# A change to a kernel

A Trainium2 kernel in Tile. Each change is traced through the code before it is run; then its result is given, and at the end why.

## The inputs

From the reference program:

~~~python
D_MODEL = 1024
BATCH = 1
SEQ = 1024
DEPTH = 1
CHUNK = 64
Q_BLOCK = 128
EPS = 1e-6
ATTN_HEADS = 16
HEAD_DIM = 64
Q_RANK = 256
KV_RANK = 128
IDX_HEADS = 16
IDX_DIM = 64
TOPK_MAX = 256
NUM_BUCKETS = 32
MAX_DISTANCE = 128
D_INNER = 2 * D_MODEL
SSD_HEADDIM = 64
SSD_HEADS = D_INNER // SSD_HEADDIM
SSD_GROUPS = 8
D_STATE = 128
CONV_W = 4
CONV_DIM = D_INNER + 2 * SSD_GROUPS * D_STATE
D_FF = -(-8 * D_MODEL // (3 * 256)) * 256
IN_SIZES = [Q_RANK, KV_RANK, IDX_DIM, IDX_HEADS, D_INNER, CONV_DIM, SSD_HEADS, D_MODEL, D_MODEL]
IN_COLS = int(sum(IN_SIZES))
IN_SPLITS = [int(v) for v in np.cumsum(IN_SIZES)[:-1]]
kernel_name = "hybrid_dsa_ssd_gated_block"
~~~

The reference program's inputs, by name, type and shape:

~~~text
x: float32 [1, 1024, 1024]
c: float32 [1, 1024]
positions: int32 [1, 1024]
ada_w: float32 [1024, 6144]
ada_b: float32 [6144]
pre_norm_mix: float32 [1024]
post_norm_mix: float32 [1024]
pre_norm_ffn: float32 [1024]
post_norm_ffn: float32 [1024]
w_in: float32 [1024, 8688]
q_norm: float32 [256]
kv_norm: float32 [128]
w_uq: float32 [256, 2048]
w_uv: float32 [16, 128, 64]
rel_bias: float32 [32, 16]
w_qidx: float32 [256, 1024]
kidx_norm: float32 [64]
conv_w: float32 [4, 4096]
conv_b: float32 [4096]
dt_bias: float32 [32]
a_log: float32 [32]
d_skip: float32 [32]
ssd_norm: float32 [2048]
w_o_attn: float32 [1024, 1024]
w_o_ssd: float32 [2048, 1024]
w_out: float32 [1024, 1024]
w_ffn_in: float32 [1024, 5632]
w_ffn_out: float32 [2816, 1024]
~~~

## The kernel

This version passes the check below. Parts that the changes do not touch are left out, as marked.

~~~python
import math
from contextlib import ExitStack, contextmanager
from itertools import zip_longest
import numpy as np
import concourse.bass as bass
import concourse.tile as tile
from concourse import mybir
F32 = mybir.dt.float32
F32R = mybir.dt.float32r
BF = mybir.dt.bfloat16
AF = mybir.ActivationFunctionType
OP = mybir.AluOpType
AX = mybir.AxisListType
P = 128
D = 1024
L = 1024
KT = D // P
NT = L // P
EPS = 1e-6
Q_RANK, KV_RANK, HEADS, HD = 256, 128, 16, 64
TOPK = 256
D_INNER, SSD_HEADS, GROUPS = 2048, 32, 8
D_FF = 2816
FT = D_FF // P
NEG = -1e30
BIGGEST = float(np.finfo(np.float32).max)
LOWEST = -BIGGEST
# ... lines 28 to 34 stand in the diff
EARLY = 20
KEPT = 2
POA_BOTH = 5
AT_IN_Q = 4
WARM = 8
Y_IN_Q = range(8, 12)
SK = 8
COLS = {}
_n = 0
for _name, _w in (("ada_b", 48), ("pre_mix", 8), ("post_mix", 8), ("pre_ffn", 8), ("post_ffn", 8),
                  ("q_norm", 2), ("kv_norm", 1), ("kidx_norm", 1), ("conv_b", 32), ("cw0", 32),
                  ("cw1", 32), ("cw2", 32), ("cw3", 32), ("ssd_norm", 16), ("c", 8)):
    COLS[_name] = (_n, _w)
    _n += _w
NVEC = _n
TC = dict(schedule_with_timeline_sim=True)
class Arena:
    def __init__(self, ctx, tc, tag, slots, cols):
        self.pool = ctx.enter_context(tc.tile_pool(name="arena" + tag, bufs=slots))
        self.slots, self.tag, self.cols = slots, tag, cols
    def __call__(self, name, shape=None, dt=F32):
        return self.pool.tile(list(shape or (P, self.cols)), dt, name=name, tag=self.tag, bufs=self.slots)
def build(tc, a, dbg=None, stop=99, slots=None):
    nc = tc.nc
    V, S, G, T, SP = nc.vector, nc.scalar, nc.gpsimd, nc.tensor, nc.sync
    ctx = ExitStack()
    n_slots = dict(H=32, Q=26, R=8, EV=9, raw=4, hi=3, lo=3)
    n_slots.update(slots or {})
    con = ctx.enter_context(tc.tile_pool(name="con", bufs=1))
    sm = ctx.enter_context(tc.tile_pool(name="sm", bufs=2))
    wp = ctx.enter_context(tc.tile_pool(name="wp", bufs=2))
    vp = ctx.enter_context(tc.tile_pool(name="vp", bufs=1))
    H_ = Arena(ctx, tc, "H", n_slots["H"], 512)
    Q = Arena(ctx, tc, "Q", n_slots["Q"], 512)
    R = Arena(ctx, tc, "R", n_slots["R"], 1024)
    EV = Arena(ctx, tc, "EV", n_slots["EV"], 512)
    pd = ctx.enter_context(tc.tile_pool(name="pd", bufs=3, space=bass.MemoryType.PSUM))
    ps = ctx.enter_context(tc.tile_pool(name="ps", bufs=5, space=bass.MemoryType.PSUM))
    dr = ctx.enter_context(tc.tile_pool(name="dr", bufs=1, space=bass.MemoryType.DRAM))
    def bank_d(name):
        return pd.tile([P, 512], F32, name=name, tag="d", bufs=3)
    def bank(name):
        return ps.tile([P, 512], F32, name=name, tag="s", bufs=5)
    def f(x):
        return x.bitcast(F32)
    def half(b):
        return slice(512 * b, 512 * b + 512)
    BS = (0, 1)
    ALL = slice(0, 512)
    P3 = ((0, 0), (0, 1), (1, 0))
    def dump(key, ap, idx=None):
        if dbg is not None and key in dbg:
            d = dbg[key] if idx is None else dbg[key][idx]
            SP.dma_start(d, ap)
    ends = {}
    @contextmanager
    def in_order(*engines, behind=False):
        traced = nc.cur_bb.bb.instructions
        n = len(traced)
        last = traced[-1]
        yield
        n = next(k for k in reversed(range(len(traced))) if traced[k] is last) + 1
        prev = dict(ends) if behind else {}
        for i in traced[n:]:
            if i.engine in engines:
                if i.engine in prev:
                    tc.add_manual_dep(i, prev[i.engine], mybir.DependencyInfo(
                        mybir.DependencyClass.NoSync, mybir.DependencyReason.DATA), reason="in_order")
                prev[i.engine] = i.name
        ends.update(prev)
    barrier = {}
    def behind(ins):
        i = ins.ins
        if i.engine in barrier:
            tc.add_manual_dep(i, barrier[i.engine], mybir.DependencyInfo(
                mybir.DependencyClass.NoSync, mybir.DependencyReason.DATA), reason="behind")
        return i.name
    class Stream:
        def __init__(self, tag, width, raw_bufs, hi_bufs, lo_bufs, ahead):
            self.q, self.used, self.tiles, self.ahead = [], 0, [], ahead
# ... lines 115 to 123 left out
        def load(self):
            src, kt = self.q[len(self.tiles)]
# ... lines 126 to 129 left out
            self.lo = behind(self.eng[len(self.tiles) % len(self.eng)].tensor_tensor(lo[:, :kt], raw[:, :kt], f(hi[:, :kt]), op=OP.subtract))
            self.tiles.append((hi, lo))
        def next(self):
            self.used += 1
            while len(self.tiles) < min(self.used - 1 + self.ahead, len(self.q)):
                self.load()
            return self.tiles[self.used - 1]
    W = Stream("w", 4, n_slots["raw"], n_slots["hi"], n_slots["lo"], n_slots["hi"] - 1)
    def small_weights(src, after=None):
# ... lines 139 to 154 left out
        o, _ = COLS[name]
# ... lines 156 to 205 left out
    def wpieces(ks, n=4):
        return [(W.next(), 0, ks[i:i + n]) for i in range(0, len(ks), n)]
# ... lines 208 to 259 left out
        return con.tile([P, 1024], F32, name="steady", tag="steady")
# ... lines 261 to 265 left out
    def ada_slow(j):
        at = col("ada_b", j)
        for h in range(2):
            t = wp.tile([P, 4, P], F32, name="adaw", tag="adaw", bufs=2).rearrange("p k m -> p (k m)")
# ... lines 270 to 272 left out
            last = next(i for i in reversed(nc.cur_bb.bb.instructions) if i.engine == mybir.EngineType.DVE)
# ... lines 274 to 280 left out
    def x_load(b, after):
        for k in range(KT):
# ... lines 283 to 286 left out
            after = nc.cur_bb.bb.instructions[-1].name
# ... lines 288 to 441 left out
        for _ in range(8):
# ... lines 443 to 447 left out
        t = vp.tile([P, NT, P], F32R, name="vt", bufs=1).rearrange("p (i k) n -> p i (k n)", i=2)
        yield t[:, 0], t[:, 1]
        for _ in range(5):
            yield Q("th", dt=F32R), Q("tl", dt=F32R)
    XC = {n: [] for n in ("1", "2", "3", "4")}
    for n, k0, b in (("11", 0, 0), ("21", 4, 0), ("22", 4, 1)):
        XC[n] = [(Hs[k0 + j][0][b], Hs[k0 + j][1][b]) for j in range(4)]
    dm1 = con.tile([P, 4], F32, name="dm1")
    V.tensor_tensor(dm1, mod[:, 4:8], mod[:, 0:4], op=OP.subtract)
    RAWS = [("w0", n_slots["raw"])] * 4 + [("uraw", 1), ("uh", 1), ("ul", 1)] + [("adaw", 2)] * 2
    raw_n = [0]
    def raw_tile(name):
        tag, bufs = RAWS[raw_n[0] % len(RAWS)]
        raw_n[0] += 1
        return wp.tile([P, 4, P], F32, name=name, tag=tag, bufs=bufs)
    def raw_load(name, ch, h):
        r = raw_tile(name)
        behind(SP.dma_start(r, a["w_in"][ch][:, 4 * h:4 * h + 4]))
        return r
    def pair_parts(src):
        hi = wp.tile([P, 4, P], F32R, name="phi", tag="w1", bufs=n_slots["hi"])
        lo = wp.tile([P, 4, P], F32R, name="plo", tag="w2", bufs=n_slots["lo"])
        behind(S.activation(hi, src, AF.Copy))
        behind(G.tensor_tensor(lo, src, f(hi), op=OP.subtract))
        return hi, lo
    def pair_product(p, w, x, start):
        for i in range(4):
            for k, (wi, xi) in enumerate(P3):
                T.matmul(p, w[wi][:, i], XC[x][i][xi], start=start and i == 0 and k == 0, stop=i == 3 and k == 2,
                         skip_group_check=True)
    def gate_pair(c0, d0, c1, d1):
        def store(t, dst, src=None):
            S.activation(t, t if src is None else src, AF.Silu)
            SP.dma_start(dst, t)
        a11, a12, w11 = ahead_w or (raw_load("a11", c0, 0), raw_load("a12", c0, 1), None)
        ahead_w.clear()
        a21, a22 = raw_load("a21", c1, 0), raw_load("a22", c1, 1)
        p, g0 = bank("p0"), EV("cg")
        pair_product(p, w11 or pair_parts(a11), "11", True)
        S.activation(g0, p, AF.Copy)
        yield
        s1, s2 = raw_tile("s1"), raw_tile("s2")
        G.tensor_tensor(s1, a21, a22, op=OP.add)
        G.tensor_tensor(s2, s1, a11, op=OP.subtract)
        p2 = bank_d("p2")
        pair_product(p2, pair_parts(a12), "21", True)
        V.tensor_tensor(g0, p2, g0, op=OP.add)
        store(g0, d0[:, half(0)])
        yield
        g1 = EV("cg")
        pair_product(p, pair_parts(s2), "2", False)
        S.activation(g1, p, AF.Copy)
        yield
        p5, u1 = bank("p5"), EV("cu")
        pair_product(p5, pair_parts(s1), "1", True)
        S.activation(u1, p5, AF.Copy)
        G.tensor_tensor(a21, a11, a21, op=OP.subtract)
        yield
        pair_product(p, pair_parts(a21), "3", False)
        V.tensor_tensor(u1, p, u1, op=OP.add)
        store(u1, d1[:, half(1)])
        G.tensor_tensor(a12, a12, s2, op=OP.subtract)
        yield
        pair_product(p5, pair_parts(a12), "22", False)
        V.tensor_tensor(g1, p5, g1, op=OP.add)
        store(g1, d0[:, half(1)])
        yield
        pair_product(p, pair_parts(a22), "4", False)
        store(EV("cu"), d1[:, half(0)], p)
        yield
    tiles = [(1 + t, d_z[t]) for t in range(2 * PAIRS)]
    ahead_w = [raw_load("a11", tiles[0][0], 0), raw_load("a12", tiles[0][0], 1)]
    ahead_w.append(pair_parts(ahead_w[0]))
    homes = t_homes()
    for j in range(4):
        x11, x12, x21, x22 = X0[j][0], X0[j][1], X0[4 + j][0], X0[4 + j][1]
        m4 = mod[:, 4 + j:5 + j]
        n_ins = len(nc.cur_bb.bb.instructions)
        V.tensor_tensor(x11, x12, x11, op=OP.subtract)
        V.scalar_tensor_tensor(x12, x22, dm1[:, j:j + 1], x12, op0=OP.add, op1=OP.subtract)
        V.scalar_tensor_tensor(x22, x22, m4, x11, op0=OP.add, op1=OP.subtract)
        V.scalar_tensor_tensor(x21, x21, m4, x22, op0=OP.add, op1=OP.subtract)
        for n, x in (("2", x22), ("1", x11), ("3", x12), ("4", x21)):
# ... lines 531 to 537 stand in the diff
    def wide(c, other=bank_d):
        W.plan(col_tile(a["w_in"][c]))
        p = [(other if b else bank_d)("pw") for b in BS]
        dense([(p[b], b, ALL) for b in BS], wpieces(ks8), Hs)
        return p
    def conv(ch, dst, other=bank_d):
        p = wide(17 + ch, other)
        ts = [EV("cv") for b in BS]
        for b in BS:
            S.activation(ts[b], p[b], AF.Identity, bias=col("conv_b", ch), scale=col("cw3", ch))
        for s, nm_ in ((1, "cw2"), (2, "cw1"), (3, "cw0")):
            w = col(nm_, ch)
            V.scalar_tensor_tensor(ts[0][:, s:], p[0][:, :512 - s], w, ts[0][:, s:], op0=OP.mult, op1=OP.add)
            V.scalar_tensor_tensor(ts[1][:, :s], p[0][:, 512 - s:], w, ts[1][:, :s], op0=OP.mult, op1=OP.add)
            V.scalar_tensor_tensor(ts[1][:, s:], p[1][:, :512 - s], w, ts[1][:, s:], op0=OP.mult, op1=OP.add)
        return [(ts[b], dst[:, half(b)]) for b in BS]
    def conv_out(outs):
        for t, dst in outs:
            S.activation(t, t, AF.Silu)
            SP.dma_start(dst, t)
    kept = steady()
    widx = kept[:, 896:1024].rearrange("p (t h) -> p t h", t=NT)
    xd = kept[:, 512:768].rearrange("p (t h) -> p t h", t=NT)
    def latents():
        rs = {}
        def squares(t, b, rows=P):
            sq = EV("sq")
            S.activation(sq[0:rows], lat[t][b][0:rows], AF.Square)
            return sq
        yield
        yield
        yield
        sums = [[squares(t, b) for t in range(2)] for b in BS]
        for b in BS:
            V.tensor_tensor(sums[b][0], sums[b][0], sums[b][1], op=OP.add)
        yield
        yield
        for b in BS:
            rs[b] = rstd([sums[b][0]], Q_RANK)
        yield
        yield
        for b in BS:
            pr = rspread(rs[b])
            for t in range(2):
                raw = lat[t][b]
                V.scalar_tensor_tensor(raw, raw, col("q_norm", t), pr, op0=OP.mult, op1=OP.mult)
                QN[t][0][b], QN[t][1][b] = split(Q, raw, "qn", lo_eng=G)
                dump("qn", raw, (t, slice(None), half(b)))
            yield
        sums = [squares(3, b, 64) for b in BS]
        yield
        yield
        for b in BS:
            rs[b] = rstd([sums[b]], 64, rows=64)
        sums = [squares(2, b) for b in BS]
        yield
        yield
        for b in BS:
            rs[2 + b] = rstd([sums[b]], KV_RANK)
            pr = rspread(rs[b])
            kn = EV("kn")
            V.scalar_tensor_tensor(kn[0:64], misc[b][0:64], col("kidx_norm")[0:64], pr[0:64], op0=OP.mult, op1=OP.mult)
            hi, lo = Q("ksh", dt=F32R), Q("ksl", dt=F32R)
            for o in (0, 64):
                S.activation(hi[o:o + 64], kn[0:64], AF.Copy)
                V.tensor_tensor(lo[o:o + 64], kn[0:64], f(hi[0:64]), op=OP.subtract)
            KS[0][b], KS[1][b] = hi, lo
            dump("kn", kn[0:64], (slice(None), half(b)))
            yield
        for b in BS:
            pt = bank("pmt")
            for t in range(4):
                T.transpose(pt[:, t * P:(t + 1) * P], misc[b][:, t * P:(t + 1) * P], ident)
            pt3 = pt.rearrange("p (t c) -> p t c", t=4)
            V.tensor_scalar(widx[:, 4 * b:4 * b + 4], pt3[:, :, 96:112], 1.0 / 32.0, None, op0=OP.mult)
            V.tensor_tensor(xd[:, 4 * b:4 * b + 4], pt3[:, :, 64:96], dtb[:, None, :].to_broadcast([P, 4, 32]), op=OP.add)
            yield
            kv, pr = lat[2][b], rspread(rs[2 + b])
            V.scalar_tensor_tensor(kv, kv, col("kv_norm"), pr, op0=OP.mult, op1=OP.mult)
            yield
# ... lines 618 to 627 stand in the diff
                kept[:, 512:768].rearrange("p (t h) -> p t h", t=NT), kept[:, 768:896].rearrange("p (c h) -> p c h", c=NCH))
    dt, acum, decay, cdec = consts(kept)
    def tied(ins, last):
        tc.add_manual_dep(ins.ins, last[ins.ins.engine], mybir.DependencyInfo(
            mybir.DependencyClass.NoSync, mybir.DependencyReason.DATA), reason="behind")
    def dt_part():
        tmp = [wp.tile([P, 4, P], F32, name="dt_tmp", tag="adaw", bufs=2).rearrange("p (i t) (u h) -> p i (t u) h", i=2, h=32)
               for _ in range(2)]
        e, q, pl, dA = (x[:, i] for x in tmp for i in range(2))
        last = {}
        for i in nc.cur_bb.bb.instructions:
            last[i.engine] = i.name
        S.activation(e, xd, AF.Abs)
        i = S.activation(e, e, AF.Exp, scale=-1.0).ins.name
        nA = con.tile([P, 32], F32, name="nA")
        tc.add_manual_dep(S.activation(nA, alb, AF.Exp).ins, i, mybir.DependencyInfo(
            mybir.DependencyClass.NoSync, mybir.DependencyReason.DATA), reason="behind")
        tied(V.tensor_scalar(q, e, 2.0, None, op0=OP.add), last)
        V.reciprocal(q, q)
        V.tensor_tensor(q, e, q, op=OP.mult)
        V.tensor_tensor(e, q, q, op=OP.mult)
        V.tensor_scalar(pl, e, 1.0 / 17.0, None, op0=OP.mult)
        for m in (15, 13, 11, 9, 7, 5, 3):
            V.scalar_tensor_tensor(pl, pl, 1.0 / m, e, op0=OP.add, op1=OP.mult)
        V.scalar_tensor_tensor(pl, pl, 1.0, q, op0=OP.add, op1=OP.mult)
        V.tensor_scalar(pl, pl, 2.0, None, op0=OP.mult)
        V.scalar_tensor_tensor(dt, xd, 0.0, pl, op0=OP.max, op1=OP.add)
        V.scalar_tensor_tensor(dA, dt, -1.0, nA[:, None, :].to_broadcast([P, NT, 32]), op0=OP.mult, op1=OP.mult)
        yield
        pc = bank("pcum")
        pcv = pc[:, 0:256].rearrange("p (c t h) -> p c t h", c=NCH, t=2)
        dAv = dA.rearrange("p (c t) h -> p c t h", t=2)
        T.matmul(pc[:, 0:256], tri, dA.rearrange("p t h -> p (t h)"), start=True, stop=False)
        T.matmul(pcv[:, :, 1, :], ones, dAv[:, :, 0, :], start=False, stop=True)
        ptot = bank("ptot")
        T.matmul(ptot[:, 0:128], ones, dAv[:, :, 0, :], start=True, stop=False)
        T.matmul(ptot[:, 0:128], ones, dAv[:, :, 1, :], start=False, stop=True)
        V.tensor_copy(acum.rearrange("p t h -> p (t h)"), pc[:, 0:256])
        tot = e[:, 0:NCH, :]
        V.tensor_copy(tot.rearrange("p c h -> p (c h)"), ptot[:, 0:128])
        V.tensor_tensor(decay.rearrange("p (c t) h -> p c t h", t=2), tot[:, :, None, :].to_broadcast([P, NCH, 2, 32]),
                        acum.rearrange("p (c t) h -> p c t h", t=2), op=OP.subtract)
        S.activation(decay, decay, AF.Exp)
        S.activation(cdec, tot, AF.Exp)
        yield
        for b in BS:
            pa = bank("pacT")
            for t in range(4):
                T.transpose(pa[0:32, t * P:(t + 1) * P], acum[:, 4 * b + t, :], ident)
            for dst, fn in ((d_ac, AF.Copy), (d_ea, AF.Exp)):
                t = EV("acT")[0:32]
                S.activation(t, pa[0:32], fn)
                S.dma_start(dst[2 * b:2 * b + 2].rearrange("c h l -> h c l"), t.rearrange("h (c l) -> h c l", c=2))
        dump("dt", dt)
        dump("acum", acum)
        S.dma_start(d_kept, kept[:, 0:896])
    if stop <= 1:
        ctx.close()
        return
    QT0 = 2
    acc = {i: (Q if i < 4 else R)(f"acc{i}") for i in range(QT0, NT)}
    wq = [None]
    def index_queries(c):
        if c % 2 == 0:
            wq[0] = small_weights(a["w_qidx"][c // 2])
        pq = [bank("pqi") for b in BS]
        dense([(pq[0][:, 256:512], 0, slice(256, 512)), (pq[1], 1, ALL)], [(wq[0], 2 * (c % 2), [0, 1])], QN)
        qss = []
        for hh in range(2):
            o, oo = 64 * hh, 64 - 64 * hh
            qs = []
            for b in BS:
                t = Q("qs", dt=F32R)
                cl = slice(256, 512) if b == 0 else ALL
                pv = pq[b][o:o + 64, cl]
                S.activation(t[o:o + 64, cl], pv, AF.Copy)
                V.tensor_tensor(t[oo:oo + 64, cl], pv, f(t[o:o + 64, cl]), op=OP.subtract)
                qs.append(t)
            qss.append(qs)
        return qss
# ... lines 708 to 731 left out
    class Ranked:
        def __init__(self, tiles, eng):
            self.tiles, self.eng = tiles, eng
            self.n = [(i + 1) * P for i in tiles]
            for name in ("c", "ce", "cand", "cnt", "kk", "ks", "sg", "tm"):
                setattr(self, name, sm.tile([P, len(tiles)], F32, name=name + "_", tag=name + eng, bufs=1))
# ... lines 738 to 740 left out
        def rows(self):
            return [(x, acc[i][:, 0:self.n[x]]) for x, i in enumerate(self.tiles)]
        def count(self, op, at, eng):
            for x, y in self.rows():
                a_ = at if isinstance(at, float) else at[:, x:x + 1]
                o, jk = self.cnt[:, x:x + 1], self.junk[:, 0:self.n[x]]
                if eng == "v" or (eng == "sv" and x):
                    if eng == "sv":
                        jk = self.late[:, 0:self.n[x]]
                    V.tensor_scalar(jk, y, a_, 0.0, op0=op, op1=OP.add, accum_out=o)
                else:
                    S.activation(jk, y, AF.Sign, scale=-1.0, bias=a_, accum_out=o)
        def take(self, eng):
            self.count(OP.is_ge, self.cand, eng)
            E, tm = self.small, self.tm
            by_sign = {"v": 0, "sv": 1, "s": len(self.tiles)}[eng]
            if by_sign < len(self.tiles):
# ... lines 758 to 762 left out
        def start(self):
            for (x, y), i in zip(self.rows(), self.tiles):
                V.memset(y[0:64, self.n[x] - 64:self.n[x]], LOWEST)
                dump("iscore", y, (i, slice(None), slice(0, self.n[x])))
            self.count(OP.is_ge, 0.0, "v")
# ... lines 768 to 798 left out
        def mark(self):
            for x, y in self.rows():
                V.tensor_scalar(y, y, self.c[:, x:x + 1], self.sg[:, x:x + 1], op0=OP.subtract, op1=OP.mult)
            self.count(OP.is_gt, 0.0, "v")
            V.tensor_scalar(self.tm, self.cnt, -1.0, float(TOPK), op0=OP.mult, op1=OP.add)
            for x, d in self.rows():
# ... lines 805 to 809 left out
                V.tensor_scalar(MK[self.tiles[x]], run, 1.0, -NEG, op0=OP.subtract, op1=OP.mult)
# ... lines 811 to 847 left out
    for _ in zip_longest(*(g.bits() for g in groups)):
# ... lines 849 to 963 left out
    def weave(x, nx, y, ny, z=iter(()), nz=0, lead=1):
        i = j = k = 0
        while i < nx or j < ny:
            if j >= ny or (i < nx and i * ny <= j * nx * lead):
                next(x, None)
                i += 1
            else:
                next(y, None)
                j += 1
            while k < nz and k * (nx + ny) < nz * (i + j):
                next(z, None)
# ... lines 975 to 984 left out
    def attention(steps, beside, fill, nf):
        ahead = biases(*steps[0])
        for n, s_ in enumerate(steps + [None]):
# ... lines 988 to 991 left out
                    vt = vp.tile([P, NT, P], F32, name="vt", bufs=1)
                    SP.dma_start(vt, d_v[hp])
                    att["w"] = small_weights(a["w_uq"][hp], rows[1]), vt
                uq, vt = att["w"]
                PR = {}
                nms, ahead = ahead, biases(*steps[n + 1]) if n + 1 < len(steps) else None
                nxt = att_scores(u, uq, nms, PR)
            prev = att.get("prev")
            out, turns = (att_out(*prev), 2 * prev[1] + 2) if prev else (iter(()), 0)
            order = [nxt]
            for i in range(4):
                order += [out] * (-(-(i + 1) * turns // 4) - order.count(out)) + [nxt]
            order.append(out)
            k = 0
            for i, g in enumerate(order):
                next(g, None)
                if n and i in (2, 5, 8):
                    next(slow, None)
                while k < nf[n] and k * len(order) < nf[n] * (i + 1):
                    next(fill, None)
                    k += 1
            if s_ is not None:
                att["prev"] = (hp, u, vt, PR)
            beside()
    rows, turn_ = [], [0]
    slow = (x for j in range(16, 48) for x in ada_slow(j))
    def ada_next():
        turn_[0] += 1
        if turn_[0] > 4:
            next(sums, None)
    def gate(c, dst, fn, scale=1.0, other=bank):
        p = wide(c, other)
        for b in BS:
            t = EV("g")
            S.activation(t, p[b], fn, scale=scale)
            SP.dma_start(dst[:, half(b)], t)
    KH = FT // 2
    d_t = dr.tile([4, 4, P, KH, P], F32, name="d_t")
    units = iter([(c, k0) for c in range(4) for k0 in (0, 4, 8)])
    sum_bufs = [wp.tile([P, 4, P], F32, name="adaw", tag="adaw", bufs=2) for _ in range(2)]
    both = vp.tile([P, NT, P], F32, name="vt", bufs=1)
    sum_bufs += [both[:, 0:4], both[:, 4:8]]
    def weight_sums(c, k0):
        n = min(4, KH - k0)
        b11, b12, b21, b22 = (x[:, 0:n] for x in sum_bufs)
        for x, t, o in ((b11, c, 0), (b12, 4 + c, 0), (b22, 4 + c, KH), (b21, c, KH)):
            tc.add_manual_dep(SP.dma_start(x, a["w_ffn_out"][t][:, o + k0:o + k0 + n]).ins, W.issue, mybir.DependencyInfo(
                mybir.DependencyClass.NoSync, mybir.DependencyReason.DATA), reason="behind")
        G.tensor_tensor(b11, b12, b11, op=OP.subtract)
        G.tensor_tensor(b12, b22, b12, op=OP.subtract)
        G.tensor_tensor(b22, b22, b11, op=OP.subtract)
        G.tensor_tensor(b21, b22, b21, op=OP.subtract)
        for i, x in enumerate((b11, b22, b12, b21)):
            SP.dma_start(d_t[i, c][:, k0:k0 + n], x)
    def ssd_sums():
        for c in range(4):
            for k0 in (0, 4):
                x, y, z = (EV("wsum", (P, 4, P)) for _ in range(3))
                def load(d, t, o):
                    tc.add_manual_dep(SP.dma_start(d, a["w_o_ssd"][t][:, o + k0:o + k0 + 4]).ins, ada_after[0], mybir.DependencyInfo(
                        mybir.DependencyClass.NoSync, mybir.DependencyReason.DATA), reason="behind")
                def store(i, d):
                    SP.dma_start(d_s[i, c][:, k0:k0 + 4], d)
                load(x, c, 0)
                load(y, 4 + c, 0)
                load(z, 4 + c, SK)
                yield
                G.tensor_tensor(x, y, x, op=OP.subtract)
                store(0, x)
                yield
                G.tensor_tensor(y, z, y, op=OP.subtract)
                store(2, y)
                yield
                G.tensor_tensor(z, x, z, op=OP.subtract)
                store(1, z)
                load(x, c, SK)
                yield
                G.tensor_tensor(x, x, z, op=OP.add)
                store(3, x)
    sums = ssd_sums()
# ... lines 1072 to 1078 stand in the diff
        W.plan(col_tile(a["w_in"][17 + ch]))
        w = wpieces(ks8)
        ends = sm.tile([P, 3], F32, name="ends")
        def tap(t, p, b, s, nm_):
            c = col(nm_, ch)
            V.scalar_tensor_tensor(t[:, s:], p[:, :512 - s], c, t[:, s:], op0=OP.mult, op1=OP.add)
            if b:
                V.scalar_tensor_tensor(t[:, :s], ends[:, 3 - s:], c, t[:, :s], op0=OP.mult, op1=OP.add)
        def first(t, p, b):
            S.activation(t, p, AF.Identity, bias=col("conv_b", ch), scale=col("cw3", ch))
            if b == 0:
                V.tensor_copy(ends, p[:, 509:512])
            tap(t, p, b, 1, "cw2")
        def others(t, p, b):
            tap(t, p, b, 2, "cw1")
            tap(t, p, b, 3, "cw0")
        def end(t, p, b):
            th = EV("th")
            S.activation(th, t, AF.Tanh)
            V.scalar_tensor_tensor(t, th, 1.0, t, op0=OP.add, op1=OP.mult)
            SP.dma_start(dst[:, half(b)], t)
        for b in BS:
            p, t = bank_d("pw"), EV("cv")
            for _ in dense_steps(p, b, w, Hs):
                if pend:
                    pend.pop(0)()
                yield
            pend.extend(lambda f_=f_, t=t, p=p, b=b: f_(t, p, b) for f_ in (first, others, end))
            pend.pop(0)()
            yield
    def gate_steps(c, dst):
        W.plan(col_tile(a["w_in"][c]))
        w = wpieces(ks8)
        for b in BS:
            p = bank_d("pw")
            yield from dense_steps(p, b, w, Hs)
            t = EV("g")
            S.activation(t, p, AF.Tanh, scale=0.5)
            SP.dma_start(dst[:, half(b)], t)
            yield
    def woven():
        for kind in WOVEN:
            if kind == "a":
                t = next(n_a)
                yield from gate_steps(49 + t, d_sga[t])
            else:
                tiles = group_tiles(next(n_x))
                for t in tiles:
                    yield from conv_steps(*t)
    n_x, n_z, n_a = iter(range(5, GROUPS)), iter(range(2 * PAIRS, 16)), iter(range(8))
    for kind in FILL:
        if kind == "x":
            conv_tile(next(convs))
        elif kind == "z":
            t = next(n_z)
            if t in (8, 10, 12):
                if t == 8:
                    dts = dt_part()
                next(dts, None)
            gate(1 + t, d_z[t], AF.Silu)
            if t == 9:
                ada_after = [W.issue]
            if t == 12:
                rows.append(ada_rows())
        else:
            t = next(n_a)
            gate(49 + t, d_sga[t], AF.Tanh, 0.5)
    rows.append(W.issue)
    halved = col("conv_b", 0, 5 * 32)
    V.tensor_scalar(halved, halved, 0.5, None, op0=OP.mult)
    units = [(hp, u) for hp in range(8) for u in U_ORDER]
    fill = woven()
    with in_order(mybir.EngineType.PE):
        attention(units, ada_next, fill, [2, 2, 4, 4] * 8 + [0])
        for _ in fill:
            pass
        while pend:
            pend.pop(0)()
    for _ in range(39):
        ada_next()
    for _ in slow:
# ... lines 1160 to 1227 left out
            zy = vp.tile([P, NT, P], F32, name="vt", bufs=1).rearrange("p k m -> p (k m)") if (4 * g + c) % 3 == 0 else R("zy")
# ... lines 1229 to 1309 left out
    def beside():
# ... lines 1311 to 1354 left out
        def two_tiles(src, ts):
            W.plan(col_tile(src[ts[0]]) + col_tile(src[ts[1]])[:1])
            return [wpieces(ks8), [(W.next(), 0, ks8[:4]), (small_weights(src[ts[1]][:, 4:8]), 0, ks8[4:])]]
# ... lines 1358 to 1388 left out
    with in_order(mybir.EngineType.PE):
        prev = done = None
        for n, s_ in enumerate([(c, g) for g in range(GROUPS) for c in range(NCH)] + [None]):
# ... lines 1392 to 1394 left out
            for _ in range(0 if s_ else 4):
                next(filler, None)
            for i, g in enumerate(steps):
                next(g)
                if i == 0 and done:
                    squares(*done)
                while k < nf and (i >= (0, 3, 5)[k] if nf == 3 else k * len(steps) < nf * (i + 1)):
                    next(filler, None)
# ... lines 1403 to 1405 left out
        for _ in filler:
# ... lines 1407 to 1423 left out
    after = {}
# ... lines 1425 to 1442 left out
        after[i1.engine], after[i2.engine] = i1.name, i2.name
# ... lines 1444 to 1548 left out
    first_w = W.next()
# ... lines 1550 to 1553 left out
    vts = vp.tile([P, NT, P], F32, name="vt", bufs=1).rearrange("p (i k) n -> p i (k n)", i=2)
# ... lines 1555 to 1610 left out
    def ssd_step(x, nxt):
        i, c = x
        ahead_of(x)
        for (_, work), got in zip(tasks[x], loaded[x]):
# ... lines 1615 to 1617 left out
        w = [first_w if x == (1, 0) else W.next(), W.next()]
# ... lines 1619 to 1654 left out
    with in_order(mybir.EngineType.PE):
        norm = [ry(0), ry(1)]
        W.eng[:] = [V]
        extra = con.tile([P, 2, 4, P], F32R, name="steady", tag="steady")
        W.spare = extra[:, 0], extra[:, 1]
        W.ahead, W.n = W.ahead + 1, 0
        for n, x in enumerate(SEQ):
            ssd_step(x, (SEQ + SEQ1)[n + 1])
            if n in (3, 5, 7, 10):
                next(norm[n >= 7])
        out = []
        for t, _ in enumerate(mixed(0, MG[0], out)):
# ... lines 1667 to 1669 left out
        for n, x in enumerate(SEQ1):
            ssd_step(x, (SEQ1 + [None])[n + 1])
            next(rest)
        out = []
        for t, _ in enumerate(mixed(1, MG[1], out)):
            for _ in range((1, 1, 0, 1, 1, 0, 0, 0)[t]):
                next(rest)
# ... lines 1677 to 1679 left out
        return wp.tile([P, 4, P], F32, name=name, tag="w" + str(part), bufs=(n_slots["raw"], n_slots["hi"], n_slots["lo"])[part])
# ... lines 1681 to 1703 left out
    held, lower_n, sum_n, ahead = {}, [0], [0], [None]
    def sum_tile(name):
        tag, bufs = SUMS[sum_n[0] % 5]
        sum_n[0] += 1
        return wp.tile([P, 4, P], F32, name=name, tag=tag, bufs=bufs)
# ... lines 1709 to 1724 left out
                both = vp.tile([P, NT, P], F32, name="vt", bufs=1)
# ... lines 1726 to 1797 left out
    with in_order(mybir.EngineType.PE, behind=True):
        fill, rest = early(range(EARLY)), residual_steps(1, *out, y1)
        for n in (2, 1, 12, 4):
            for _ in range(n):
                next(fill)
            next(rest)
        next(rest, None)
        ffn_sums(x1, y1)
        parts_eng[0] = G
        for _ in fill:
# ... lines 1808 to 1811 left out
    vts = vp.tile([P, NT, P], F32, name="vt", bufs=1).rearrange("p (i k) n -> p i (k n)", i=2)
# ... lines 1813 to 2063 left out
~~~

## The check

Each version is built for the chip and then run in the instruction-level simulator with its race detector on. The run must end, and the outputs must be finite and agree with the reference within bounds. A version can fail by a data race, a semaphore race, a deadlock, NaN or inf, wrong values, a read of memory that it has not written, or a refusal by the build. The simulator fills memory that was never written with NaN and refuses most reads of bytes that still belong to an earlier tile. Tile gives a tile its slot at its first write; tiles of one tag take their slots in the order in which the code first writes them, while other ready work may be reordered; a deadlock over slots is found when the kernel is built.

## Change 1, to the kernel above

~~~diff
--- before.py
+++ after.py
@@ -28,7 +28,7 @@
 QC = 256
 ORDERED = (mybir.EngineType.PE, mybir.EngineType.Activation, mybir.EngineType.DVE)
 PAIRS, BETWEEN = 4, (1, 1, 1, 1)
-FILL = "x" * (20 - sum(BETWEEN)) + "z" * 8 + "a" * 8
+FILL = "x" * (18 - sum(BETWEEN)) + "z" * 8 + "a" * 6 + "x" * 2 + "a" * 2
 WOVEN = "XXX"
 U_ORDER = (0, 1, 2, 3)
 NCH = L // QC
@@ -531,7 +531,7 @@
             hi, lo = next(homes)
             split_to(x, hi, lo)
             XC[n].append((hi, lo))
-        for i in nc.cur_bb.bb.instructions[n_ins:] if j > 1 else ():
+        for i in nc.cur_bb.bb.instructions[n_ins:] if j else ():
             if i.engine in copied:
                 tc.add_manual_dep(i, copied[i.engine], mybir.DependencyInfo(
                     mybir.DependencyClass.NoSync, mybir.DependencyReason.DATA), reason="behind")
@@ -618,10 +618,10 @@
     with in_order(mybir.EngineType.PE):
         norms, convs = latents(), iter([x for g in range(5) for x in group_tiles(g)])
         for i in range(PAIRS):
-            for _ in gate_pair(*tiles[2 * i], *tiles[2 * i + 1]):
-                next(norms, None)
             for _ in range(BETWEEN[i]):
                 conv_out(conv(*next(convs), bank))
+                next(norms, None)
+            for _ in gate_pair(*tiles[2 * i], *tiles[2 * i + 1]):
                 next(norms, None)
     def consts(kept):
         return (kept[:, 0:256].rearrange("p (t h) -> p t h", t=NT), kept[:, 256:512].rearrange("p (t h) -> p t h", t=NT),
@@ -1072,7 +1072,7 @@
     def conv_tile(t):
         conv_out(conv(*t))
         conv_n[0] += 1
-        if conv_n[0] > FILL.count("x") - 12:
+        if conv_n[0] <= 12:
             weight_sums(*next(units))
     pend, conv_n = [], [0]
     def conv_steps(ch, dst):
~~~

### Trace

1. The diff, in order.
   - `FILL` becomes 14 "x", 8 "z", 6 "a", 2 "x", 2 "a".
   - The NoSync edges to `copied` now also cover j = 1.
   - In each of four rounds the between-conv and its `next(norms)` precede `gate_pair`. This touches tags w0/w1/w2, EV and PSUM tags s/d.
   - `weight_sums` runs for `conv_n[0] <= 12` instead of the last 12. This touches tags adaw and vt, and DRAM `d_t`.

2. Counts in `FILL`. BETWEEN sums to 4, so x = 14 + 2 = 16; with the four between-convs that is 20. `convs` covers groups 0 to 4, and the old string consumed 4 + 16 = 20 too. "a" is 6 + 2 = 8, matching `iter(range(8))`. "z" is 8, for t = 8..15. No iterator runs short.

3. Do the two late convs read anything changed by then? They use `col("conv_b", ch)` and `cw*`. `halved` multiplies `conv_b` by 0.5 only after the whole loop, so the late convs read unhalved values and Tile keeps the write behind those reads. Their destinations are DRAM slices of group 4, given by `next(convs)` in the same order.

4. `weight_sums` count. `units` holds 4 × 3 = 12 entries. Old: `conv_n` 5..16, twelve calls. New: 1..12, also twelve. All twelve fall inside the first 14 "x", so `d_t` is completely written and `next(units)` never runs out.

5. Could `sum_bufs` meet `dt_part`? `dt_part` makes two "adaw" tiles (bufs=2) at t == 8. `sum_bufs` hold both adaw slots until their last use. That is conv 12, traced before the first "z". Under the old condition, late convs 15 and 16 would have used the buffers after `dt_part`'s writes; `<= 12` removes that. `both` (vt) is first written at conv 1; the vt home of an XC tile is last read by the fourth `gate_pair`, traced before. The DMA waits on that release, and nothing earlier needs the new tile.

6. The `copied` edges. The statement `for i in ...[n_ins:] if j else ()` slices only the instructions traced in trip j. j = 0 gives nothing, while 1, 2 and 3 give edges to `copied[i.engine]`. The definition of `copied` is left out, but the loop reads it without the printed body updating it, so its names are of instructions already traced. These edges from later to earlier instructions on one engine close no cycle here, since the earlier ones need no slot whose release waits for these later ones.

7. First round, weight slots. Before the loop `ahead_w` holds a11 and a12 in w0 and one pair in w1 and w2. Then `conv` calls `wpieces(ks8)`: two `W.next()`, `ahead` = 3 − 1 = 2. The first call loads up to min(0 + 2, ...) beyond earlier entries, the second is capped by `len(self.q)`. So two pieces come in. w1: 1 + 2 = 3 of 3; w2: 3 of 3; w0: 2 + 2 = 4 of 4, if the left-out load uses those tags as `first_w`-era names suggest. Is that a deadlock? The conv matmuls need only these two pieces. Then `gate_pair` asks for a21 and a22 in w0; the conv raws are released once split. `pair_parts(a12)` takes a slot released by the conv matmuls or by the "11" product, both earlier on PE. It closes exactly at the limit.

8. Middle round. `raw_n` is 6 on entering pair 1: ul, adaw, adaw, w0, w0, w0. conv 1 precedes it with no pair tile live, so its two w0 raws fit. The last round is alike, with the sequence ending in a gate instead of a conv.

9. `norms` phase. `gate_pair` yields 7 times, so 4 × 8 = 32 nexts, against 19 yields in `latents`. Now conv0 is next 1, gate0 is 2–8, conv1 is 9, gate1 10–16, conv2 17. Sums are made at next 4, after gate0's third yield: g1 plus four squares is 5 EV of 9 (formerly g1, u1 and four, 6). At next 12, g1 plus four squares is 5. conv1 at 9 and conv2 at 17 meet no unfinished squares. QN, KS, `widx` and `xd` finish by next 19, before `dt_part` reads `xd`.

10. PSUM. conv uses one "d" and one "s" bank, consumed before the gate's `p`. Inside a gate `p` and `p5` are held, plus one latents bank at a time, within 5. `start` on `p` clears only that bank; the Trainium skill's PSUM page confines the zero region to the 2 KiB bank × written quadrants, so the shifted interleaving does not disturb another tile's sum.

11. conv0 reads `Hs` and the XC folding writes `X0` tiles and homes. `XC["11"]` already aliased `Hs`, so those are still live, and later convs in the passing order read them too.

12. Weighing. No fault appears. The riskiest access is conv0's pieces beside the prefetched pair, closed by two pieces capped by `len(self.q)` against 3 slots. The residual risk is in left-out load lines. The forecast is a pass.

Verdict before the run: it passes the check (chance of passing: 84 in 100).

### Result

The version passed the check.

## Why change 1 passed

A near version deadlocked:

~~~text
DeadlockException: Deadlock detected!
Tile steady_5185 (needed by I-5186, InstDMACopy from kernel.py::263) is waiting for a slot of tag 'steady' (without tag= or offset=, a tile's tag is its name) of pool 'con' (bufs=1); all of that tag's slots are held by steady_854.
Tile vt_6307 (needed by I-6308, InstDMACopy from kernel.py::993) is waiting for a slot of tag 'vt' (without tag= or offset=, a tile's tag is its name) of pool 'vp' (bufs=1); all of that tag's slots are held by vt_3744.
Tile dt_tmp_4789 (needed by I-4791, InstActivation from kernel.py::640) is waiting for a slot of tag 'adaw' of pool 'wp' (bufs=2); all of that tag's slots are held by adaw_3742, adaw_3743.
[cut]
~~~

From that version to this one:

~~~diff
--- before.py
+++ after.py
@@ -29,5 +29,5 @@
 ORDERED = (mybir.EngineType.PE, mybir.EngineType.Activation, mybir.EngineType.DVE)
 PAIRS, BETWEEN = 4, (1, 1, 1, 1)
-FILL = "x" * (16 - sum(BETWEEN)) + "z" * 8 + "a" * 8 + "x" * 4
+FILL = "x" * (18 - sum(BETWEEN)) + "z" * 8 + "a" * 6 + "x" * 2 + "a" * 2
 WOVEN = "XXX"
 U_ORDER = (0, 1, 2, 3)
@@ -1073,5 +1073,5 @@
         conv_out(conv(*t))
         conv_n[0] += 1
-        if conv_n[0] > FILL.count("x") - 12:
+        if conv_n[0] <= 12:
             weight_sums(*next(units))
     pend, conv_n = [], [0]
~~~

The place that decides is tag `adaw` of pool `wp`, with 2 slots. `sum_bufs` takes both and `weight_sums` uses them until its twelfth call. `dt_part` then writes two `dt_tmp` tiles on the same tag at the first "z", t == 8.

In this version `FILL` opens with 14 "x", and `if conv_n[0] <= 12:` makes all twelve calls at convs 1 to 12. The last use of `sum_bufs` is therefore traced before `dt_part`.

The near version had 12 "x" before the "z" run and 4 at the end. Its condition `conv_n[0] > FILL.count("x") - 12` placed calls at convs 5 to 16, so the last four came after `dt_part`. The message shows the result: `dt_tmp_4789` waits for `adaw`, held by `adaw_3742, adaw_3743`. `vt_6307` waits for `vt_3744`, which is `both`. The late calls were likely stuck behind the `dt_part` work through tags taken in code order, such as EV; the message does not print that link.

The starting kernel used the same condition safely because all 16 "x" came before any "z". The deciding rule, from the check's text and the message, is that a tile gets its slot at first write, in code order within a tag, once an earlier holder has no use left.

On a chip. No chip run of this version is shown, and a pass in the simulator leaves that open.

The trace in hindsight. The forecast was right. Step 5 decided it: it placed the twelfth call before the first "z" and named late convs 15 and 16 as the hazard under the old condition, the same kind of hold that the near version's message shows. Steps 2 and 4 recount correctly.

Step 8 is false in "The last round is alike": `raw_n` enters the last pair at 18, and 18 mod 9 is 0, so it takes four w0, then uraw and uh, while pair 1 takes ul, two adaw and three w0.

Step 7 guessed the left-out tags of `load`, and step 6 rested on the left-out definition of `copied`. The pass shows that neither guess hid a fault in the build or the simulator; it does not show that the guesses describe the left-out lines.

To carry over. When work that holds pool tiles across many calls is moved or its trigger changed, find its last call in code order and check that it precedes the first write of any later tile that needs the same tag's slots.
